# A change to a kernel

A Trainium2 kernel in raw Bass. Each change is traced through the code before it is run; then its result is given, and at the end why.

## The inputs

From the reference program:

~~~python
D_MODEL = 1024
BATCH = 1
SEQ = 1024
DEPTH = 2
CHUNK = 64
N_EVEN = (DEPTH + 1) // 2
N_ODD = DEPTH // 2
D_FF = 4 * D_MODEL
RMS_EPS = 1e-6
RET_WIDTH = D_MODEL // 2
RET_HEADS = 4
RET_HEAD_DIM = RET_WIDTH // RET_HEADS
RET_ROPE_BASE = 10000.0
GN_EPS = 1e-5
POOL_WIDTH = D_MODEL - RET_WIDTH
POOL_WINDOWS = (2, 4, 8, 16)
POOL_GROUPS = len(POOL_WINDOWS)
POOL_GROUP_DIM = POOL_WIDTH // POOL_GROUPS
AB_IN_WIDTH = 4 * RET_WIDTH + POOL_WIDTH
AB_OUT_WIDTH = RET_WIDTH + POOL_WIDTH
ATT_HEADS = 16
ATT_HEAD_DIM = D_MODEL // ATT_HEADS
LEFT_CHUNKS = 8
BAND = (LEFT_CHUNKS + 1) * CHUNK
REL_CLIP = 128
N_REL = 2 * REL_CLIP + 1
NEG_INF = -1e30
kernel_name = "hybrid_retention_pool_chunkattn_trunk"
_drawn_inputs = setup_inputs
def setup_inputs(seed: int = 0) -> dict:
    key = jax.random.key(seed)
    ks = jax.random.split(key, 16)
    f32 = jnp.float32
    def nrm(k, shape, scale):
        return jax.random.normal(k, shape, f32) * scale
    return {
        "x": nrm(ks[0], (BATCH, SEQ, D_MODEL), 1.0),
        "mix_norm": 1.0 + nrm(ks[1], (DEPTH, D_MODEL), 0.05),
        "ffn_norm": 1.0 + nrm(ks[2], (DEPTH, D_MODEL), 0.05),
        "w_ffn_in": nrm(ks[3], (DEPTH, D_MODEL, D_FF), D_MODEL ** -0.5),
        "w_ffn_out": nrm(ks[4], (DEPTH, D_FF, D_MODEL), D_FF ** -0.5),
        "ab_w_in": nrm(ks[5], (N_EVEN, D_MODEL, AB_IN_WIDTH), D_MODEL ** -0.5),
        "ab_gn_gain": 1.0 + nrm(ks[6], (N_EVEN, RET_WIDTH), 0.05),
        "ab_w_pool": nrm(ks[7], (N_EVEN, POOL_GROUPS, POOL_GROUP_DIM, POOL_GROUP_DIM), POOL_GROUP_DIM ** -0.5),
        "ab_pool_scale": 1.0 + nrm(ks[8], (N_EVEN, POOL_WIDTH), 0.1),
        "ab_w_out": nrm(ks[9], (N_EVEN, AB_OUT_WIDTH, D_MODEL), AB_OUT_WIDTH ** -0.5),
        "c_w_qkv": nrm(ks[10], (N_ODD, D_MODEL, 3 * D_MODEL), D_MODEL ** -0.5),
        "c_rel_bias": nrm(ks[11], (N_ODD, ATT_HEADS, N_REL), 0.5),
        "c_w_out": nrm(ks[12], (N_ODD, D_MODEL, D_MODEL), D_MODEL ** -0.5),
        "final_norm": 1.0 + nrm(ks[13], (D_MODEL,), 0.05),
    }
def setup_inputs(seed=0):
    import zlib
    import numpy as np
    out = dict(_drawn_inputs(seed))
    spreads = {}
    factors = {'ab_gn_gain': 2.897, 'c_rel_bias': 2.669}
    for name, (base, spread) in spreads.items():
        noise = np.random.default_rng([zlib.crc32(name.encode()), seed]).standard_normal(out[name].shape)
        drawn = base * np.exp(spread * noise) if base else spread * noise
        out[name] = __import__('jax').numpy.asarray(drawn.astype(out[name].dtype))
    for name, factor in factors.items():
        out[name] = (out[name] * factor).astype(out[name].dtype)
    return out
~~~

## The kernel

This version passes the check below. Parts that the changes do not touch are left out, as marked.

~~~python
from contextlib import ExitStack
import concourse.bass as bass
from concourse import mybir
P = 128
D = 1024
S = 1024
KT = D // P
HALF = 512
FB = 4
RET_HEADS = 4
POOL_WINDOWS = (2, 4, 8, 16)
POOL_GROUPS = len(POOL_WINDOWS)
EDGE = POOL_WINDOWS[-1]
ATT_GROUPS = 8
DH = 64
QT = S // P
BAND = 640
# ... lines 18 to 22 left out
N_OUT0 = 4 * RET_HEADS + POOL_GROUPS
N_MLP0 = N_OUT0 + KT
N_ATT = N_MLP0 + 2 * KT * FB
# ... lines 26 to 31 stand in the diff
C_ID = 0
C_GAIN = C_ID + P
C_GN = C_GAIN + 5 * KT
C_PS = C_GN + RET_HEADS
# ... lines 36 to 41 left out
class Chain:
    def __init__(self, eng, sem):
        self.eng, self.sem, self.base, self.k = eng, sem, 0, 0
    def link(self, ins):
        ins.then_inc(self.sem, 1)
        self.k += 1
        self.eng.wait_ge(self.sem, self.base + self.k)
    def enter(self, i, per):
        outer = (self.base, self.k)
        self.base, self.k = self.base + self.k + i * per, 0
        return outer
    def leave(self, outer, per, count):
        assert self.k == per, (self.k, per)
        self.base, self.k = outer[0], outer[1] + per * count
def trunk_kernel(nc, weights, x_in, small, rot, decay, w_pool, rel, out, spill):
    with ExitStack() as ctx:
        def sb(name, shape, dt=F32):
            return ctx.enter_context(nc.sbuf_tensor(name, shape, dt))
        def sem(name):
            return ctx.enter_context(nc.semaphore(name))
# ... lines 62 to 64 left out
        X = sb("X", [P, KT, S])
        G_hi = sb("G_hi", [P, KT, S], F32R)
        G_lo = sb("G_lo", [P, KT, S], F32R)
        a_at = next_place()
        A_hi = sb("A_hi", [P, KT, S], F32R)
        A_lo = sb("A_lo", [P, KT, S], F32R)
        raw = sb("raw", [P, 2, S])
        W_hi = sb("W_hi", [P, 2, KT, P], F32R)
        W_lo = sb("W_lo", [P, 2, KT, P], F32R)
        R = sb("R", [P, S])
# ... lines 75 to 84 stand in the diff
        PMf = PM[:, :, :].rearrange("p b n -> p (b n)")
        qT, kT, vT, V, gate = X[:, 0, :], X[:, 1, :], X[:, 2, :], X[:, 3, :], X[:, 4, :]
        OT = X[:, 2, :]
        Xf = X[:, :, :].rearrange("p k n -> p (k n)")
        probs = [Xf[:, 5 * S + HALF * i:5 * S + HALF * (i + 1)] for i in range(3)]
        sq_head = X[:, 5, :]
# ... lines 91 to 97 stand in the diff
        Q_s = [alias(f"Q_s{a}", [P, S], F32R, x_at + 4 * S * a) for a in (0, 1)]
        K_s = [alias(f"K_s{a}", [P, S], F32R, x_at + 4 * S * (2 + a)) for a in (0, 1)]
        K_lo = alias("K_lo", [P, S], F32R, x_at + 4 * S * 4)
        VV = alias("VV", [P, QT, 2 * P], F32R, x_at + 4 * S * 5)
        PT = alias("PT", [P, 2, 2, BAND], F32R, t_at + 4 * 2 * BAND)
        B = [alias(f"B{a}", [P, S], F32, a_at + 4 * S * (KT * (a + 1) - 1)) for a in (0, 1)]
        bias = [B[a][:, 0:BAND] for a in (0, 1)]
# ... lines 105 to 108 left out
        O_ps = [PM[:, 2 + a, 0:2 * P] for a in (0, 1)]
        q_in, k_in, v_in = Tf[:, 0:S], Tf[:, 2 * BAND:2 * BAND + S], Tf[:, 2 * BAND + S:2 * BAND + 2 * S]
        raw_landed = [sem("raw_landed0"), sem("raw_landed1")]
# ... lines 112 to 129 stand in the diff
        av_turned, av_hi, av_ready = sem("av_turned"), sem("av_hi"), sem("av_ready")
        b_masked, b_landed, b_ready = sem("b_masked"), sem("b_landed"), sem("b_ready")
        s_done, negm_ready, exp_done, pt_done, pt_hi, pt_ready, o_done, o_free, ot_done = (
            sem("s_done"), sem("negm_ready"), sem("exp_done"), sem("pt_done"), sem("pt_hi"), sem("pt_ready"),
            sem("o_done"), sem("o_free"), sem("ot_done"))
        share_ready = sem("share_ready")
# ... lines 136 to 139 left out
        def _(sp):
            sp.dma_start(raw[:, 0, :], weights[0]).then_inc(raw_landed[0], 16)
            sp.dma_start(raw[:, 1, :], weights[1]).then_inc(raw_landed[1], 16)
            with sp.Fori(1, N_UNITS // 2) as j:
                for s in (0, 1):
                    sp.wait_ge(w_lo, 2 * j + (s - 1))
                    sp.dma_start(raw[:, s:s + 1, :],
                                 weights[bass.ds(2 * j + s, 1)].rearrange("u p n -> p u n")).then_inc(raw_landed[s], 16)
        @block.gpsimd
        def _(pool):
# ... lines 150 to 165 stand in the diff
                pool.dma_start(spill[m], X[:, m, :]).then_inc(spilled, 16)
            pool.wait_ge(spilled, 16 * KT)
            pool.wait_ge(r_ready, 3)
            for a in (0, 1):
                pool.memset(bias[a][0:DH, BAND - DH:BAND], MASKED).then_inc(b_masked, 1)
                pool.memset(bias[a][DH:P, 0:DH], MASKED).then_inc(b_masked, 1)
            def bias_tiles(g):
# ... lines 173 to 175 left out
                pool.wait_ge(b_landed, g * 32 + 32)
                for a in (0, 1):
# ... lines 178 to 184 stand in the diff
            bias_tiles(0)
            with pool.Fori(1, ATT_GROUPS) as g:
                pool.wait_ge(negm_ready, g * (2 * QT))
                bias_tiles(g)
            pool.wait_ge(a_ready, KT * (FB + 2))
            for m in range(KT):
                pool.dma_start(X[:, m, :], spill[m]).then_inc(x_landed[m], 16)
            for m in range(KT):
                pool.wait_ge(y_ready, m + 1)
                pool.dma_start(out[m], X[:, m, :]).then_inc(out_landed, 16)
# ... lines 195 to 227 stand in the diff
                    last = pe.matmul(PM[:, half, :], ones_h[:, :], OT[:, HALF * half:HALF * (half + 1)],
                                     start=True, stop=True)
# ... lines 230 to 248 stand in the diff
                        q0, n, kt = RET_STEPS[y]
                        pe.wait_ge(p_ready, h * N_RET + (y + 1))
                        if kt == 0 and q0:
                            pe.wait_ge(o_evac, 2 * h + 1)
                        end = kt == (3 if q0 < HALF else 7)
                        pe.matmul(PM[:, 3, q0 % HALF:q0 % HALF + n], V[:, P * kt:P * (kt + 1)], probs[y % 3][:, 0:n],
                                  start=(kt == 0), stop=end).then_inc(pv_done, 1)
                    if x < N_RET:
                        q0, n, kt = RET_STEPS[x]
                        pe.matmul(PM[:, x % 3, 0:n], kT[:, P * kt:P * (kt + 1)], qT[:, q0:q0 + n],
                                  start=True, stop=True).then_inc(score_done, 1)
            def pool_product(i):
# ... lines 261 to 270 stand in the diff
                last.then_inc(pool_mm, 1)
            pe.wait_ge(const_landed, 16)
# ... lines 273 to 306 stand in the diff
            def scores(g, tile):
                t, a = tile // 2, tile % 2
# ... lines 309 to 312 left out
                first = tile % 2 if banks == 1 else 0
# ... lines 314 to 320 left out
                for c in range(banks):
                    keys = slice(P * (t + 1) - w + n * c, P * (t + 1) - w + n * (c + 1))
                    last = pe.matmul(PM[:, first + c, 0:n], Q_s[a][own, queries], K_lo[own, keys],
# ... lines 324 to 343 left out
            def attention(g, n):
# ... lines 345 to 349 left out
                for tile in range(2 * QT):
# ... lines 351 to 355 left out
                    for b in range(w // P):
                        last = pe.transpose(turned[a][:, P * b:P * (b + 1)], prob[a][:, P * b:P * (b + 1)], ident)
# ... lines 358 to 365 left out
            def turn_output(g):
                pe.wait_ge(o_free, g * (2 * QT) + 2 * QT)
                for t in range(QT):
                    last = pe.transpose(PMf[:, P * t:P * (t + 1)], O_sb[:, t, :], ident)
                last.then_inc(ot_done, 1)
            def pair_units(g, j, slot):
                for u in range(3):
                    n = slot + u
# ... lines 374 to 383 stand in the diff
                for b in (1, 2):
                    pair_units(2 * i + b, j + 3 * i + 3 * b // 2, 3 * b % 2)
                    attention(2 * i + b, N_ATT + 3 * b + 3 + 6 * i)
            g = ATT_GROUPS - 1
            pair_units(g, j + 3 * g // 2, 3 * g % 2)
            attention(g, N_ATT + 3 * g + 3)
# ... lines 390 to 396 stand in the diff
            def split_w(j, s):
                if isinstance(j, int) and 2 * j + s >= N_UNITS:
                    return
                act.wait_ge(raw_landed[s], 16 * j + 16)
# ... lines 401 to 473 stand in the diff
                    outer = chain.enter(i, per)
                    for s in (0, 1):
                        act.wait_ge(unit_read, n0 + fb * (2 * KT) + 2 * i + (s + 1))
# ... lines 477 to 480 left out
            def mlp(v, n0, fill):
                per = KT
                with act.Fori(0, FB - 1) as fb:
                    outer = chain.enter(fb, per)
# ... lines 485 to 491 left out
            finish_norm(1, N_OUT0 // 2)
            mlp(2, N_MLP0, 1)
            def exp_tile(g, tile):
# ... lines 495 to 501 stand in the diff
                for tile in range(2 * QT):
                    a, w = tile % 2, min(BAND, P * (tile // 2 + 1))
                    act.wait_ge(pt_done, g * (2 * QT) + (tile + 1))
                    act.copy(PT[:, a, 0, 0:w], turned[a][:, 0:w]).then_inc(pt_hi, 1)
                    if tile + 2 < 2 * QT:
                        exp_tile(g, tile + 2)
            def hi_parts(u, g, n):
                act.wait_ge(unit_read, n)
                src, to = (q_in, Q_s) if u == 0 else (k_in, K_s)
# ... lines 511 to 540 left out
        def _(dve):
            chain = Chain(dve, dve_step)
            link = chain.link
            def banks(s):
                return PUf[:, S * s:S * (s + 1)]
            def split_w(j, s):
                if isinstance(j, int) and 2 * j + s >= N_UNITS:
                    return
                dve.wait_ge(w_hi, 2 * j + s + 1)
# ... lines 550 to 564 stand in the diff
                    dve.tensor_copy(R[:, :], T[:, 2, :]).then_inc(ss_added, 1)
                else:
                    dve.wait_ge(ss_added, KT * v + m)
# ... lines 568 to 602 stand in the diff
                ins.then_inc(unit_read, 1)
                dve.wait_ge(unit_read, 2 * j + s + 1)
                dve.tensor_tensor(dst, dst, T[:, 2, :], ALU.add).then_inc(rotated, 1)
            def gn_center(h):
                dve.wait_ge(gn_mean, h + 1)
# ... lines 608 to 636 stand in the diff
                    if x >= 3:
                        dve.wait_ge(pv_done, h * N_RET + (x - 2))
# ... lines 639 to 652 stand in the diff
                    dve.wait_ge(pooled, i)
                tok = X[:, 0, :]
                ins = dve.tensor_tensor(tok, banks(s), R[:, :], ALU.mult)
                ins.then_inc(unit_read, 1)
                dve.wait_ge(unit_read, 2 * j + s + 1)
                cur = tok
                for step in range(i + 1):
                    lag = 1 << step
                    nxt = X[:, 1 if step % 2 == 0 else 3, :]
                    dve.tensor_copy(nxt[:, 0:lag], cur[:, 0:lag])
# ... lines 663 to 668 stand in the diff
                dve.scalar_tensor_tensor(out=y[:, EDGE:S], in0=cur[:, EDGE:S], scalar=1.0 / POOL_WINDOWS[i],
# ... lines 670 to 697 stand in the diff
                src = banks(s) if isinstance(m, int) else banks(s).rearrange("p (o n) -> p o n", o=1)
                return dve.tensor_tensor(x, x, src, ALU.add)
            def finish_norm(v, j0, landed=0):
                for m in range(KT):
                    if landed:
                        dve.wait_ge(x_landed[m], landed)
# ... lines 704 to 710 stand in the diff
                inverse_root(v)
            def mlp_in(n0, fill, fb):
                with dve.Fori(0, KT // 2) as i:
                    for s in (0, 1):
                        j = n0 // 2 + fb * KT + i
                        at = KT * fill + fb * KT + 2 * i + s
# ... lines 717 to 724 left out
            def mlp(v, n0, fill):
# ... lines 726 to 733 left out
                finish_norm(v, (n0 + KT) // 2 + (FB - 1) * KT)
            finish_norm(1, N_OUT0 // 2, landed=32)
            mlp(2, N_MLP0, 1)
# ... lines 737 to 743 stand in the diff
                    dve.wait_ge(o_done, g * (2 * QT) + (tile + 1))
                    link(dve.tensor_scalar(to, of, share, None, ALU.mult))
                else:
                    dve.scalar_tensor_tensor(out=to, in0=of, scalar=share, in1=to, op0=ALU.mult,
                                             op1=ALU.add).then_inc(o_free, 1)
            def biased(g, tile):
                a, w = tile % 2, min(BAND, P * (tile // 2 + 1))
# ... lines 751 to 760 stand in the diff
                                  VV[:, :, 0:P].bitcast(F32), ALU.subtract).then_inc(av_ready, 1)
                for tile in range(2 * QT):
                    a, w = tile % 2, min(BAND, P * (tile // 2 + 1))
# ... lines 764 to 770 stand in the diff
                        output(g, tile - 1, 0)
                        output(g, tile - 1, 1)
                output(g, 2 * QT - 1, 0)
# ... lines 774 to 778 left out
            def pair(g, j, slot):
                def at(u):
# ... lines 781 to 785 left out
                for a in (0, 1):
                    own, other = slice(DH * a, DH * (a + 1)), slice(DH * (1 - a), DH * (2 - a))
                    ins = dve.tensor_tensor(Q_s[a][other, :], q_in[own, :], Q_s[a][own, :].bitcast(F32), ALU.subtract)
# ... lines 789 to 799 left out
                for a in (0, 1):
                    own = slice(DH * a, DH * (a + 1))
                    ins = dve.tensor_tensor(K_lo[own, :], k_in[own, :], K_s[a][own, :].bitcast(F32), ALU.subtract)
# ... lines 803 to 830 left out
def _units(w):
    rows, cols = w.shape[0] // D, w.shape[1] // P
    return w.reshape(rows, KT, P, cols, P).transpose(0, 3, 2, 1, 4).reshape(rows * cols, P, D)
def _tables():
    import numpy as np
    f = np.float32
    half = P // 2
# ... lines 838 to 840 left out
    rot = np.stack([np.concatenate([cos, cos]), np.concatenate([-sin, sin])], 1).astype(f)
# ... lines 842 to 848 left out
def kernel(x, mix_norm, ffn_norm, w_ffn_in, w_ffn_out, ab_w_in, ab_gn_gain, ab_w_pool, ab_pool_scale, ab_w_out,
# ... lines 850 to 857 left out
    ret = RET_HEADS * P
    w_in = ab_w_in[0]
    turned = np.concatenate([np.arange(0, P, 2), np.arange(1, P, 2)])
    parts = []
    for h in range(RET_HEADS):
# ... lines 863 to 869 stand in the diff
            parts.append(_units(w_ffn_out[layer][fb * D:(fb + 1) * D]))
# ... lines 871 to 876 left out
    rot, decay, cnt = _tables()
# ... lines 878 to 901 left out
~~~

## The check

Each version is built for the chip and then run in the instruction-level simulator with its race detector on. The run must end, and the outputs must be finite and agree with the reference within bounds. A version can fail by a data race, a semaphore race, a deadlock, NaN or inf, wrong values, a read of memory that it has not written, or a refusal by the build. The simulator fills memory that was never written with NaN and refuses most reads of bytes that still belong to an earlier tile.

## Change 1, to the kernel above

~~~diff
--- before.py
+++ after.py
@@ -26,6 +26,10 @@
 N_OUT1 = N_ATT + 3 * ATT_GROUPS
 N_MLP1 = N_OUT1 + KT
 N_UNITS = N_MLP1 + 2 * KT * FB
+def head_pair(h):
+    return 0 if isinstance(h, int) and h == 0 else 2 * h + POOL_GROUPS // 2
+def head_tile(h):
+    return 0 if isinstance(h, int) and h == 0 else h + POOL_GROUPS
 RET_STEPS = [(max(HALF * half, P * j), HALF * (half + 1) - max(HALF * half, P * j), j)
              for half in (0, 1) for j in range(4 * (half + 1))]
 N_RET = len(RET_STEPS)
@@ -75,10 +79,11 @@
         t_at = next_place()
         T = sb("T", [P, 4, S])
         C = sb("C", [P, C_ALL])
-        ones_d = sb("ones_d", [P, P])
         ones_h = sb("ones_h", [P, P])
+        root = sb("root", [P, 4 * QT])
         eps = sb("eps", [P, 2])
-        row = sb("row", [P, 6 * 16])
+        row = sb("row", [P, 3 * 2 * QT + 1])
+        WP = sb("WP", [P, POOL_GROUPS * P])
         PU = ctx.enter_context(nc.psum_tensor("PU", [P, 4, HALF], F32))
         PM = ctx.enter_context(nc.psum_tensor("PM", [P, 4, HALF], F32))
         PUf = PU[:, :, :].rearrange("p b n -> p (b n)")
@@ -91,7 +96,6 @@
         dec = X[:, 7, :]
         cosR, sinR = T[:, 0, :], T[:, 1, :]
         O_sb = X[:, 7, :].rearrange("p (t f) -> p t f", t=QT)
-        WP = X[:, 4, :]
         ident = C[:, C_ID:C_ID + P]
         def alias(name, shape, dt, offset):
             return nc.alloc_sbuf_tensor_at(name, shape, dt, offset=offset)
@@ -112,18 +116,20 @@
         w_hi, w_lo = sem("w_hi"), sem("w_lo")
         unit_done = sem("unit_done")
         unit_read = sem("unit_read")
-        g_src, g_hi, g_ready = sem("g_src"), sem("g_hi"), sem("g_ready")
+        g_hi, g_ready = sem("g_hi"), sem("g_ready")
         a_src, a_hi, a_ready = sem("a_src"), sem("a_hi"), sem("a_ready")
         sq_ready, ss_added = sem("sq_ready"), sem("ss_added")
-        stat_done, sd_ready, r_ready = sem("stat_done"), sem("sd_ready"), sem("r_ready")
+        stat_done, sd_ready, inv_ready, spread_done, r_ready = (
+            sem("stat_done"), sem("sd_ready"), sem("inv_ready"), sem("spread_done"), sem("r_ready"))
         x_landed = [sem(f"x_landed{m}") for m in range(KT)]
         const_landed, const_set = sem("const_landed"), sem("const_set")
         rot_landed, dec_landed, wp_landed = sem("rot_landed"), sem("dec_landed"), sem("wp_landed")
         rotated, v_turned, v_ready = sem("rotated"), sem("v_turned"), sem("v_ready")
         gate_exp = sem("gate_exp")
         score_done, p_ready, pv_done, o_evac = sem("score_done"), sem("p_ready"), sem("pv_done"), sem("o_evac")
-        gn_mean, gn_centered, gn_sq, gn_var, gn_sd = (sem("gn_mean"), sem("gn_centered"), sem("gn_sq"),
-                                                      sem("gn_var"), sem("gn_sd"))
+        gn_mean, gn_centered, gn_sq, gn_var, gn_sd, gn_inv, gn_spread = (
+            sem("gn_mean"), sem("gn_centered"), sem("gn_sq"), sem("gn_var"), sem("gn_sd"), sem("gn_inv"),
+            sem("gn_spread"))
         pooled, pool_mm = sem("pooled"), sem("pool_mm")
         spilled = sem("spilled")
         qk_hi, qk_ready = sem("qk_hi"), sem("qk_ready")
@@ -150,16 +156,19 @@
             pool.dma_start(C[:, :], small).then_inc(const_landed, 16)
             for m in range(KT):
                 pool.dma_start(X[:, m, :], x_in[m]).then_inc(x_landed[m], 16)
+            pool.dma_start(T[:, 0:2, :], rot).then_inc(rot_landed, 16)
+            pool.dma_start(WP[:, :], w_pool).then_inc(wp_landed, 16)
             pool.wait_ge(r_ready, 1)
-            pool.dma_start(T[:, 0:2, :], rot).then_inc(rot_landed, 16)
             pool.dma_start(dec, decay[0]).then_inc(dec_landed, 16)
+            pool.wait_ge(pool_mm, POOL_GROUPS)
             with pool.Fori(1, RET_HEADS) as h:
                 pool.wait_ge(p_ready, h * N_RET)
                 pool.dma_start(X[:, 7:8, :], decay[bass.ds(h, 1)].rearrange("h p n -> p h n")).then_inc(dec_landed, 16)
-            pool.wait_ge(a_src, RET_HEADS)
-            pool.dma_start(WP[:, 0:POOL_GROUPS * P], w_pool).then_inc(wp_landed, 16)
+            pool.wait_ge(pv_done, RET_HEADS * N_RET)
+            for m in (0, 1, 3, 6, 7):
+                pool.dma_start(X[:, m, :], x_in[m]).then_inc(x_landed[m], 16)
             pool.wait_ge(a_ready, KT)
-            for m in range(KT):
+            for m in (2, 4, 5):
                 pool.dma_start(X[:, m, :], x_in[m]).then_inc(x_landed[m], 16)
             for m in range(KT):
                 pool.wait_ge(unit_read, N_ATT - KT + m + 1)
@@ -178,7 +187,7 @@
                     for rows, first, end in ((slice(0, DH), 0, BAND - DH), (slice(DH, P), DH, BAND)):
                         near = rel_t[a][rows, REL - (end - (BAND - REL)):REL][:, ::-1]
                         far = rel_t[a][rows, REL - 1:REL].to_broadcast([DH, BAND - REL - first])
-                        zero = row[rows, 94:95]
+                        zero = row[rows, 48:49]
                         for to, of in ((slice(BAND - REL, end), near), (slice(first, BAND - REL), far)):
                             pool.tensor_tensor(bias[a][rows, to], of, zero.to_broadcast([DH, to.stop - to.start]),
                                                ALU.add).then_inc(b_ready, 1)
@@ -195,33 +204,50 @@
             pool.wait_ge(out_landed, 16 * KT)
         @block.tensor
         def _(pe):
-            def unit(j, s, hi, lo, ready=None, base=0, between=None):
-                pe.wait_ge(w_lo, 2 * j + s + 1)
-                if not (isinstance(j, int) and j == 0):
-                    pe.wait_ge(unit_read, 2 * j + s - 1)
-                for k in range(KT):
+            def tiles(j, s, hi, lo, ks, ready=None, base=0):
+                for k in ks:
                     if ready is not None:
                         pe.wait_ge(ready, base + k + 1)
-                    if between is not None and k == KT - 2:
-                        between()
                     for n, (w, x) in enumerate(((W_hi, hi), (W_hi, lo), (W_lo, hi))):
                         for half in (0, 1):
                             last = pe.matmul(PU[:, 2 * s + half, :], w[:, s, k, :],
                                              x[:, k, HALF * half:HALF * (half + 1)],
                                              start=(k == 0 and n == 0), stop=(k == KT - 1 and n == 2))
+                return last
+            def enter_unit(j, s):
+                pe.wait_ge(w_lo, 2 * j + s + 1)
+                if not (isinstance(j, int) and j == 0):
+                    pe.wait_ge(unit_read, 2 * j + s - 1)
+            def unit(j, s, hi, lo, ready=None, base=0, between=None, tile=KT - 2):
+                enter_unit(j, s)
+                if between is not None:
+                    tiles(j, s, hi, lo, range(tile), ready, base)
+                    between()
+                last = tiles(j, s, hi, lo, range(tile if between is not None else 0, KT), ready, base)
                 last.then_inc(unit_done, 1)
-            def phase(j0, hi, lo, ready, base, pairs=KT // 2):
+            def phase(j0, hi, lo, ready, base, norm=None, pairs=KT // 2):
                 unit(j0, 0, hi, lo, ready, base)
-                unit(j0, 1, hi, lo)
+                if norm is not None:
+                    norm_sums(norm)
+                unit(j0, 1, hi, lo, between=None if norm is None else (lambda: spread(norm)), tile=3)
                 with pe.Fori(1, pairs) as i:
                     for s in (0, 1):
                         unit(j0 + i, s, hi, lo)
-            def mean_of_squares(v):
+            def sums(to, of):
+                for c in range(QT):
+                    last = pe.matmul(to[:, c:c + 1], of[:, P * c:P * (c + 1)], ones_h[:, 0:1], start=True, stop=True)
+                return last
+            def spread_out(to, cols):
+                for c in range(QT):
+                    last = pe.matmul(to[:, P * c:P * (c + 1)], root[:, cols + c:cols + c + 1].to_broadcast([P, P]),
+                                     ident, start=True, stop=True)
+                return last
+            def norm_sums(v):
                 pe.wait_ge(ss_added, KT * (v + 1))
-                for half in (0, 1):
-                    last = pe.matmul(PM[:, half, :], ones_d[:, :], R[:, HALF * half:HALF * (half + 1)],
-                                     start=True, stop=True)
-                last.then_inc(stat_done, 1)
+                sums(PM[:, 0, :], R).then_inc(stat_done, 1)
+            def spread(v):
+                pe.wait_ge(inv_ready, v + 1)
+                spread_out(PMf[:, 0:S], QT).then_inc(spread_done, 1)
             def group_mean(h):
                 pe.wait_ge(o_evac, 2 * h + 2)
                 for half in (0, 1):
@@ -230,19 +256,19 @@
                 last.then_inc(gn_mean, 1)
             def group_var(h):
                 pe.wait_ge(gn_sq, h + 1)
-                for half in (0, 1):
-                    last = pe.matmul(PM[:, 2 + half, :], ones_h[:, :], sq_head[:, HALF * half:HALF * (half + 1)],
-                                     start=True, stop=True)
-                last.then_inc(gn_var, 1)
+                sums(PM[:, 2, :], sq_head).then_inc(gn_var, 1)
+            def group_spread(h):
+                pe.wait_ge(gn_inv, h + 1)
+                spread_out(PMf[:, S:2 * S], 3 * QT).then_inc(gn_spread, 1)
             def retention(h, first):
-                pe.wait_ge(unit_read, 4 * h + 3)
+                pe.wait_ge(unit_read, 2 * head_pair(h) + 3)
                 for c in range(QT):
                     last = pe.transpose(PMf[:, P * c:P * (c + 1)], vT[:, P * c:P * (c + 1)], ident)
                 last.then_inc(v_turned, 1)
                 pe.wait_ge(v_ready, h + 1)
                 pe.wait_ge(rotated, 2 * h + 2)
                 if not first:
-                    pe.wait_ge(gn_sd, h)
+                    pe.wait_ge(a_src, h + POOL_GROUPS)
                 for x in range(N_RET + 3):
                     if x >= 3:
                         y = x - 3
@@ -261,10 +287,8 @@
                 if i == 0:
                     pe.wait_ge(wp_landed, 16)
                 pe.wait_ge(pooled, i + 1)
-                if i == 1:
-                    pe.wait_ge(gn_sd, RET_HEADS)
-                if i >= 2:
-                    pe.wait_ge(a_src, RET_HEADS + i - 1)
+                if i >= 1:
+                    pe.wait_ge(a_src, i)
                 for half in (0, 1):
                     last = pe.matmul(PM[:, 2 * (i % 2) + half, :], WP[:, P * i:P * (i + 1)],
                                      X[:, 6 + i % 2, HALF * half:HALF * (half + 1)], start=True, stop=True)
@@ -273,34 +297,56 @@
             pe.wait_ge(const_set, 1)
             for s in (0, 1):
                 unit(0, s, G_hi, G_lo, g_ready if s == 0 else None)
-                if s == 0:
-                    mean_of_squares(0)
+            norm_sums(0)
+            spread(0)
             for s in (0, 1):
                 unit(1, s, G_hi, G_lo)
             retention(0, True)
-            with pe.Fori(1, RET_HEADS) as h:
-                unit(2 * h, 0, G_hi, G_lo)
-                group_mean(h - 1)
-                unit(2 * h, 1, G_hi, G_lo)
-                group_var(h - 1)
-                unit(2 * h + 1, 0, G_hi, G_lo)
-                unit(2 * h + 1, 1, G_hi, G_lo)
-                retention(h, False)
-            j = 2 * RET_HEADS
+            j = head_pair(0) + 2
             unit(j, 0, G_hi, G_lo)
-            group_mean(RET_HEADS - 1)
+            group_mean(0)
             unit(j, 1, G_hi, G_lo)
-            group_var(RET_HEADS - 1)
+            group_var(0)
+            unit(j + 1, 0, G_hi, G_lo, between=lambda: group_spread(0))
             pool_product(0)
-            unit(j + 1, 0, G_hi, G_lo)
             pool_product(1)
             unit(j + 1, 1, G_hi, G_lo)
             pool_product(2)
+            j = head_pair(1)
+            unit(j, 0, G_hi, G_lo)
             pool_product(3)
-            phase(N_OUT0 // 2, A_hi, A_lo, a_ready, 0)
+            unit(j, 1, G_hi, G_lo)
+            for s in (0, 1):
+                unit(j + 1, s, G_hi, G_lo)
+            retention(1, False)
+            with pe.Fori(2, RET_HEADS) as h:
+                j = head_pair(h)
+                unit(j, 0, G_hi, G_lo)
+                group_mean(h - 1)
+                unit(j, 1, G_hi, G_lo)
+                group_var(h - 1)
+                unit(j + 1, 0, G_hi, G_lo, between=lambda: group_spread(h - 1))
+                unit(j + 1, 1, G_hi, G_lo)
+                retention(h, False)
+            j, last_head = N_OUT0 // 2, RET_HEADS - 1
+            enter_unit(j, 0)
+            tiles(j, 0, A_hi, A_lo, range(1), a_ready)
+            group_mean(last_head)
+            tiles(j, 0, A_hi, A_lo, range(1, 4), a_ready)
+            group_var(last_head)
+            tiles(j, 0, A_hi, A_lo, range(4, KT - 1), a_ready)
+            group_spread(last_head)
+            enter_unit(j, 1)
+            tiles(j, 1, A_hi, A_lo, range(KT - 3))
+            tiles(j, 0, A_hi, A_lo, range(KT - 1, KT), a_ready).then_inc(unit_done, 1)
+            tiles(j, 1, A_hi, A_lo, range(KT - 3, KT)).then_inc(unit_done, 1)
+            with pe.Fori(1, KT // 2) as i:
+                for s in (0, 1):
+                    unit(j + i, s, A_hi, A_lo)
             def mlp(v, n0, fill):
-                mean_of_squares(v)
-                with pe.Fori(0, FB) as fb:
+                phase(n0 // 2, G_hi, G_lo, g_ready, KT * v, norm=v)
+                phase((n0 + KT) // 2, A_hi, A_lo, a_ready, KT * fill)
+                with pe.Fori(1, FB) as fb:
                     phase(n0 // 2 + fb * KT, G_hi, G_lo, g_ready, KT * v)
                     phase((n0 + KT) // 2 + fb * KT, A_hi, A_lo, a_ready, KT * fill + fb * KT)
             mlp(1, N_MLP0, 1)
@@ -374,10 +420,10 @@
                     unit(j + n // 2, n % 2, G_hi, G_lo, between=(lambda: first_scores(g)) if u == 2 else None)
                     if u == 0:
                         turn_output(g - 1)
-            mean_of_squares(2)
             j = N_ATT // 2
             unit(j, 0, G_hi, G_lo, g_ready, 2 * KT)
-            unit(j, 1, G_hi, G_lo)
+            norm_sums(2)
+            unit(j, 1, G_hi, G_lo, between=lambda: spread(2), tile=3)
             unit(j + 1, 0, G_hi, G_lo, between=lambda: first_scores(0))
             attention(0, N_ATT + 3)
             with pe.Fori(0, ATT_GROUPS // 2 - 1) as i:
@@ -390,7 +436,8 @@
             turn_output(g)
             phase(N_OUT1 // 2, A_hi, A_lo, a_ready, KT * (FB + 1))
             mlp(3, N_MLP1, FB + 2)
-            mean_of_squares(4)
+            norm_sums(4)
+            spread(4)
         @block.scalar
         def _(act):
             chain = Chain(act, act_step)
@@ -401,73 +448,100 @@
                 if not (isinstance(j, int) and j == 0):
                     act.wait_ge(unit_done, 2 * j + s - 1)
                 act.copy(W_hi[:, s, :, :].rearrange("p k n -> p (k n)"), raw[:, s, :]).then_inc(w_hi, 1)
-            def split_g(v, m):
-                act.wait_ge(g_src, KT * v + m + 1)
-                act.copy(G_hi[:, m, :], T[:, m % 2, :]).then_inc(g_hi, 1)
+            def split_g(v, m, ready, count):
+                at = C_GAIN + KT * v + m
+                act.wait_ge(ready, count)
+                act.activation(G_hi[:, m, :], X[:, m, :], ACT.Copy, scale=C[:, at:at + 1]).then_inc(g_hi, 1)
             def square_x(v, m):
                 if m >= 2:
                     act.wait_ge(ss_added, KT * v + m - 1)
                 act.activation(T[:, 2 + m % 2, :], X[:, m, :], ACT.Square).then_inc(sq_ready, 1)
-            def root(v):
+            def norm_root(v):
                 act.wait_ge(stat_done, v + 1)
-                act.activation(R[:, :], PMf[:, 0:S], ACT.Sqrt, bias=eps[:, 0:1]).then_inc(sd_ready, 1)
+                act.activation(root[:, 0:QT], PM[:, 0, 0:QT], ACT.Sqrt, bias=eps[:, 0:1],
+                               scale=P / D).then_inc(sd_ready, 1)
+            def norm_scale(v):
+                act.wait_ge(spread_done, v + 1)
+                act.copy(R[:, :], PMf[:, 0:S]).then_inc(r_ready, 1)
             def split_a(at, src, m):
                 act.wait_ge(a_src, at + 1)
                 act.copy(A_hi[:, m, :], src).then_inc(a_hi, 1)
             split_w(0, 0)
+            act.wait_ge(const_landed, 16)
+            act.wait_ge(const_set, 1)
             for m in range(KT):
-                split_g(0, m)
+                split_g(0, m, x_landed[m], 16)
                 if m == 1:
                     split_w(0, 1)
-            act.wait_ge(const_set, 1)
             for m in range(KT):
                 square_x(0, m)
-            root(0)
+            split_w(1, 0)
+            norm_root(0)
+            norm_scale(0)
             def gn_square(h):
                 act.wait_ge(gn_centered, h + 1)
                 act.activation(sq_head, OT, ACT.Square).then_inc(gn_sq, 1)
             def gn_root(h):
                 act.wait_ge(gn_var, h + 1)
-                act.activation(T[:, 3, :], PMf[:, S:2 * S], ACT.Sqrt, bias=eps[:, 1:2]).then_inc(gn_sd, 1)
-                act.wait_ge(a_src, h + 1)
-                act.copy(A_hi[:, bass.ds(h, 1), :], T[:, 3:4, :]).then_inc(a_hi, 1)
-            def head(h, first):
-                split_w(2 * h + 1, 0)
-                if not first:
-                    gn_square(h - 1)
-                split_w(2 * h + 1, 1)
-                if not first:
-                    gn_root(h - 1)
-                split_w(2 * h + 2, 0)
-                split_w(2 * h + 2, 1)
+                act.activation(root[:, 2 * QT:3 * QT], PM[:, 2, 0:QT], ACT.Sqrt, bias=eps[:, 1:2]).then_inc(gn_sd, 1)
+            def gn_split(h):
+                at = head_tile(h)
+                act.wait_ge(a_src, at + 1)
+                act.copy(A_hi[:, bass.ds(at, 1), :], T[:, 3:4, :]).then_inc(a_hi, 1)
+            def head_end(h):
+                j = head_pair(h)
                 act.wait_ge(v_turned, h + 1)
                 act.copy(V, PMf[:, 0:S]).then_inc(v_ready, 1)
-                act.wait_ge(unit_read, 4 * h + 4)
-                act.activation(T[:, 3, :], gate, ACT.Exp, scale=-1.0).then_inc(gate_exp, 1)
+                act.wait_ge(unit_read, 2 * j + 4)
+                act.activation(T[:, 3, :], gate, ACT.Sigmoid).then_inc(gate_exp, 1)
                 for half in (0, 1):
                     act.wait_ge(pv_done, h * N_RET + (4 if half == 0 else N_RET))
                     act.copy(OT[:, HALF * half:HALF * (half + 1)], PM[:, 3, :]).then_inc(o_evac, 1)
-            head(0, True)
-            with act.Fori(1, RET_HEADS) as h:
-                head(h, False)
-            j = 2 * RET_HEADS
+            split_w(1, 1)
+            for s in (0, 1):
+                split_w(2, s)
+            head_end(0)
+            j = head_pair(0) + 2
             split_w(j + 1, 0)
+            gn_square(0)
+            split_w(j + 1, 1)
+            gn_root(0)
+            gn_split(0)
+            split_w(j + 2, 0)
+            split_a(1, T[:, 2, :], 1)
+            split_a(2, T[:, 2, :], 2)
+            split_w(j + 2, 1)
+            split_a(3, T[:, 2, :], 3)
+            j = head_pair(1)
+            split_w(j + 1, 0)
+            split_a(4, T[:, 2, :], 4)
+            split_w(j + 1, 1)
+            split_w(j + 2, 0)
+            split_w(j + 2, 1)
+            head_end(1)
+            with act.Fori(2, RET_HEADS) as h:
+                j = head_pair(h)
+                split_w(j + 1, 0)
+                gn_square(h - 1)
+                split_w(j + 1, 1)
+                gn_root(h - 1)
+                gn_split(h - 1)
+                split_w(j + 2, 0)
+                split_w(j + 2, 1)
+                head_end(h)
             gn_square(RET_HEADS - 1)
-            split_w(j + 1, 1)
             gn_root(RET_HEADS - 1)
-            for i in range(POOL_GROUPS):
-                if i < 2:
-                    split_w(j + 2, i)
-                split_a(RET_HEADS + i, T[:, 2, :], RET_HEADS + i)
+            gn_split(RET_HEADS - 1)
             def finish_norm(v, j0):
                 for m in range(KT):
                     split_w(j0 + 1 + m // 2, m % 2)
                     if v < 4:
-                        split_g(v, m)
+                        split_g(v, m, unit_read, 2 * j0 + m + 1)
                     else:
                         act.wait_ge(unit_read, 2 * j0 + m + 1)
                     square_x(v, m)
-                root(v)
+                norm_root(v)
+                norm_scale(v)
             def mlp_in(n0, fill, fb):
                 per = 2
                 with act.Fori(0, KT // 2) as i:
@@ -495,7 +569,7 @@
                 a, w = tile % 2, min(BAND, P * (tile // 2 + 1))
                 act.wait_ge(negm_ready, g * (2 * QT) + (tile + 1))
                 act.activation(prob[a][:, 0:w], prob[a][:, 0:w], ACT.Exp, scale=-1.0,
-                               bias=row[:, 16 + tile:17 + tile], accum_out=row[:, 32 + tile:33 + tile]).then_inc(exp_done, 1)
+                               bias=row[:, tile:tile + 1], accum_out=row[:, 16 + tile:17 + tile]).then_inc(exp_done, 1)
             def attention(g):
                 act.wait_ge(av_turned, g + 1)
                 act.copy(VV[:, :, 0:P], PMf[:, S:2 * S].rearrange("p (k n) -> p k n", k=QT)).then_inc(av_hi, 1)
@@ -550,15 +624,12 @@
                 dve.tensor_tensor(W_lo[:, s, :, :].rearrange("p k n -> p (k n)"), raw[:, s, :],
                                   W_hi[:, s, :, :].rearrange("p k n -> p (k n)").bitcast(F32),
                                   ALU.subtract).then_inc(w_lo, 1)
-            def scale_g(v, m):
+            def split_g(v, m):
                 at = C_GAIN + KT * v + m
-                if m >= 2:
-                    dve.wait_ge(g_ready, KT * v + m - 1)
-                dve.tensor_scalar(T[:, m % 2, :], X[:, m, :], C[:, at:at + 1], None, ALU.mult).then_inc(g_src, 1)
-            def split_g(v, m):
                 dve.wait_ge(g_hi, KT * v + m + 1)
-                dve.tensor_tensor(G_lo[:, m, :], T[:, m % 2, :], G_hi[:, m, :].bitcast(F32),
-                                  ALU.subtract).then_inc(g_ready, 1)
+                dve.scalar_tensor_tensor(out=G_lo[:, m, :], in0=X[:, m, :], scalar=C[:, at:at + 1],
+                                         in1=G_hi[:, m, :].bitcast(F32), op0=ALU.mult,
+                                         op1=ALU.subtract).then_inc(g_ready, 1)
             def add_squares(v, m):
                 dve.wait_ge(sq_ready, KT * v + m + 1)
                 if m == 0:
@@ -568,35 +639,31 @@
                     dve.tensor_tensor(R[:, :], R[:, :], T[:, 2 + m % 2, :], ALU.add).then_inc(ss_added, 1)
             def inverse_root(v):
                 dve.wait_ge(sd_ready, v + 1)
-                dve.reciprocal(R[:, :], R[:, :]).then_inc(r_ready, 1)
+                dve.reciprocal(root[:, QT:2 * QT], root[:, 0:QT]).then_inc(inv_ready, 1)
                 dve.wait_ge(r_ready, v + 1)
             def done(j, s):
                 dve.wait_ge(unit_done, 2 * j + s + 1)
-            dve.memset(ones_d[:, :], 1.0 / D)
             dve.memset(ones_h[:, :], 1.0 / P)
-            dve.memset(row[:, 94:95], 0.0)
+            dve.memset(row[:, 48:49], 0.0)
             dve.memset(eps[:, 0:1], RMS_EPS)
             dve.memset(eps[:, 1:2], GN_EPS).then_inc(const_set, 1)
             dve.wait_ge(const_landed, 16)
             split_w(0, 0)
-            for m in range(KT + 1):
-                if m < KT:
-                    dve.wait_ge(x_landed[m], 16)
-                    scale_g(0, m)
-                if m >= 1:
-                    split_g(0, m - 1)
-                if m == 2:
+            for m in range(KT):
+                split_g(0, m)
+                if m == 1:
                     split_w(0, 1)
             for m in range(KT):
                 add_squares(0, m)
+            split_w(1, 0)
             inverse_root(0)
             dve.wait_ge(rot_landed, 16)
             link(dve.tensor_tensor(cosR, cosR, R[:, :], ALU.mult))
             link(dve.tensor_tensor(sinR, sinR, R[:, :], ALU.mult))
-            def rotate(j, s, dst):
+            def rotate(j, s, dst, before):
                 done(j, s)
-                if not (isinstance(j, int) and j + s == 0):
-                    dve.wait_ge(rotated, j + s)
+                if not (isinstance(before, int) and before == 0):
+                    dve.wait_ge(rotated, before)
                 dve.tensor_tensor(dst, banks(s), cosR, ALU.mult)
                 dve.tensor_tensor(T[0:64, 2, :], banks(s)[64:128], sinR[0:64], ALU.mult)
                 ins = dve.tensor_tensor(T[64:128, 2, :], banks(s)[0:64], sinR[64:128], ALU.mult)
@@ -608,29 +675,35 @@
                 dve.tensor_tensor(OT, OT, PMf[:, 0:S], ALU.subtract).then_inc(gn_centered, 1)
             def gn_scale(h):
                 dve.wait_ge(gn_sd, h + 1)
-                link(dve.reciprocal(T[:, 3, :], T[:, 3, :]))
-                link(dve.tensor_tensor(T[:, 3, :], T[:, 3, :], OT, ALU.mult))
+                dve.reciprocal(root[:, 3 * QT:4 * QT], root[:, 2 * QT:3 * QT]).then_inc(gn_inv, 1)
+                dve.wait_ge(gn_spread, h + 1)
+                link(dve.tensor_tensor(T[:, 3, :], PMf[:, S:2 * S], OT, ALU.mult))
                 gain = C[:, C_GN + h:C_GN + h + 1] if isinstance(h, int) else C[:, bass.ds(h + C_GN, 1)]
                 dve.scalar_tensor_tensor(out=T[:, 3, :], in0=T[:, 3, :], scalar=gain, in1=gate, op0=ALU.mult,
                                          op1=ALU.mult).then_inc(a_src, 1)
-                dve.wait_ge(a_hi, h + 1)
-                dve.tensor_tensor(A_lo[:, bass.ds(h, 1), :], T[:, 3:4, :], A_hi[:, bass.ds(h, 1), :].bitcast(F32),
+                at = head_tile(h)
+                dve.wait_ge(a_hi, at + 1)
+                dve.tensor_tensor(A_lo[:, bass.ds(at, 1), :], T[:, 3:4, :], A_hi[:, bass.ds(at, 1), :].bitcast(F32),
                                   ALU.subtract).then_inc(a_ready, 1)
-            def head(h, first):
-                rotate(2 * h, 0, qT)
-                split_w(2 * h + 1, 0)
-                if not first:
+            def head(h, norm=True):
+                j = head_pair(h)
+                rotate(j, 0, qT, 2 * h)
+                if not (isinstance(h, int) and h == 0):
+                    split_w(j + 1, 0)
+                if norm:
                     gn_center(h - 1)
-                rotate(2 * h, 1, kT)
-                split_w(2 * h + 1, 1)
-                if not first:
+                if isinstance(h, int) and h == 1:
+                    pool_scale(3)
+                rotate(j, 1, kT, 2 * h + 1)
+                split_w(j + 1, 1)
+                if norm:
                     gn_scale(h - 1)
-                done(2 * h + 1, 0)
+                done(j + 1, 0)
                 dve.tensor_tensor(vT, banks(0), R[:, :], ALU.mult).then_inc(unit_read, 1)
-                split_w(2 * h + 2, 0)
-                done(2 * h + 1, 1)
+                split_w(j + 2, 0)
+                done(j + 1, 1)
                 dve.tensor_tensor(gate, banks(1), R[:, :], ALU.mult).then_inc(unit_read, 1)
-                split_w(2 * h + 2, 1)
+                split_w(j + 2, 1)
                 dve.wait_ge(dec_landed, 16 * h + 16)
                 for x, (q0, n, kt) in enumerate(RET_STEPS):
                     dve.wait_ge(score_done, h * N_RET + (x + 1))
@@ -639,14 +712,7 @@
                     dve.tensor_tensor(probs[x % 3][:, 0:n], PM[:, x % 3, 0:n],
                                       dec[:, q0 - P * kt:q0 - P * kt + n], ALU.mult).then_inc(p_ready, 1)
                 dve.wait_ge(gate_exp, h + 1)
-                link(dve.tensor_scalar(T[:, 3, :], T[:, 3, :], 1.0, None, ALU.add))
-                link(dve.reciprocal(T[:, 3, :], T[:, 3, :]))
-                link(dve.tensor_tensor(gate, gate, T[:, 3, :], ALU.mult))
-            head(0, True)
-            with dve.Fori(1, RET_HEADS) as h:
-                outer = chain.enter(h - 1, 5)
-                head(h, False)
-                chain.leave(outer, 5, RET_HEADS - 1)
+                dve.tensor_tensor(gate, gate, T[:, 3, :], ALU.mult)
             def pool_window(j, s, i):
                 done(j, s)
                 if i:
@@ -663,6 +729,8 @@
                     link(dve.tensor_tensor(nxt[:, lag:S], cur[:, lag:S], cur[:, 0:S - lag], ALU.add))
                     cur = nxt
                 y = X[:, 6 + i % 2, :]
+                if i >= 2:
+                    dve.wait_ge(pool_mm, i - 1)
                 cnt = C[:, C_CNT + EDGE * i:C_CNT + EDGE * (i + 1)]
                 link(dve.tensor_tensor(y[:, 0:EDGE], cur[:, 0:EDGE], cnt, ALU.mult))
                 dve.tensor_tensor(y[:, 0:EDGE], y[:, 0:EDGE], tok[:, 0:EDGE], ALU.subtract)
@@ -670,28 +738,34 @@
                                          in1=tok[:, EDGE:S], op0=ALU.mult, op1=ALU.subtract).then_inc(pooled, 1)
             def pool_scale(i):
                 dve.wait_ge(pool_mm, i + 1)
-                dve.wait_ge(a_ready, RET_HEADS + i)
+                dve.wait_ge(a_ready, i + 1)
                 dve.tensor_scalar(T[:, 2, :], PMf[:, S * (i % 2):S * (i % 2 + 1)], C[:, C_PS + i:C_PS + i + 1],
                                   None, ALU.mult).then_inc(a_src, 1)
-                at = RET_HEADS + i
-                dve.wait_ge(a_hi, at + 1)
-                dve.tensor_tensor(A_lo[:, at, :], T[:, 2, :], A_hi[:, at, :].bitcast(F32),
+                dve.wait_ge(a_hi, i + 2)
+                dve.tensor_tensor(A_lo[:, i + 1, :], T[:, 2, :], A_hi[:, i + 1, :].bitcast(F32),
                                   ALU.subtract).then_inc(a_ready, 1)
-            j = 2 * RET_HEADS
+            head(0, norm=False)
+            j = head_pair(0) + 2
             pool_window(j, 0, 0)
             split_w(j + 1, 0)
-            gn_center(RET_HEADS - 1)
+            gn_center(0)
             pool_window(j, 1, 1)
             split_w(j + 1, 1)
-            gn_scale(RET_HEADS - 1)
+            gn_scale(0)
             pool_window(j + 1, 0, 2)
             split_w(j + 2, 0)
             pool_scale(0)
+            pool_scale(1)
             pool_window(j + 1, 1, 3)
             split_w(j + 2, 1)
-            pool_scale(1)
             pool_scale(2)
-            pool_scale(3)
+            head(1, norm=False)
+            with dve.Fori(2, RET_HEADS) as h:
+                outer = chain.enter(h - 2, 1)
+                head(h)
+                chain.leave(outer, 1, RET_HEADS - 2)
+            gn_center(RET_HEADS - 1)
+            gn_scale(RET_HEADS - 1)
             def add_unit(j, s, m):
                 done(j, s)
                 x = X[:, m, :] if isinstance(m, int) else X[:, bass.ds(m, 1), :]
@@ -704,7 +778,6 @@
                     add_unit(j0 + m // 2, m % 2, m).then_inc(unit_read, 1)
                     dve.wait_ge(unit_read, 2 * j0 + m + 1)
                     if v < 4:
-                        scale_g(v, m)
                         split_g(v, m)
                     split_w(j0 + 1 + m // 2, m % 2)
                     add_squares(v, m)
@@ -737,7 +810,7 @@
             dve.wait_ge(spilled, 16 * KT)
             def output(g, tile, part):
                 t, a = tile // 2, tile % 2
-                to, share = O_sb[:, t, DH * a:DH * (a + 1)], row[:, 48 + tile:49 + tile]
+                to, share = O_sb[:, t, DH * a:DH * (a + 1)], row[:, 32 + tile:33 + tile]
                 of = O_ps[a][:, P * part + DH * a:P * part + DH * (a + 1)]
                 if part == 0:
                     dve.wait_ge(share_ready, g * (2 * QT) + (tile + 1))
@@ -751,10 +824,10 @@
                 banks = 2 if w > HALF else 1
                 first = tile % 2 if banks == 1 else 0
                 dve.wait_ge(s_done, g * (2 * QT) + (tile + 1))
-                dve.memset(row[:, 64 + tile:65 + tile], 0.0)
+                dve.memset(row[:, 32 + tile:33 + tile], 0.0)
                 two = [x.rearrange("p (c n) -> p c n", c=banks) for x in (prob[a][:, 0:w], bias[a][:, BAND - w:BAND])]
                 dve.tensor_tensor_reduce(two[0], PM[:, first:first + banks, 0:w // banks], two[1], -1.0,
-                                         3.0e38, ALU.add, ALU.min, row[:, 16 + tile:17 + tile]).then_inc(negm_ready, 1)
+                                         3.0e38, ALU.add, ALU.min, row[:, tile:tile + 1]).then_inc(negm_ready, 1)
             def attention(g):
                 dve.wait_ge(av_hi, g + 1)
                 dve.tensor_tensor(VV[:, :, P:2 * P], PMf[:, S:2 * S].rearrange("p (k n) -> p k n", k=QT),
@@ -764,7 +837,7 @@
                     if tile + 2 < 2 * QT:
                         biased(g, tile + 2)
                     dve.wait_ge(pt_hi, g * (2 * QT) + (tile + 1))
-                    dve.reciprocal(row[:, 48 + tile:49 + tile], row[:, 32 + tile:33 + tile]).then_inc(share_ready, 1)
+                    dve.reciprocal(row[:, 32 + tile:33 + tile], row[:, 16 + tile:17 + tile]).then_inc(share_ready, 1)
                     dve.tensor_tensor(PT[:, a, 1, 0:w], turned[a][:, 0:w], PT[:, a, 0, 0:w].bitcast(F32),
                                       ALU.subtract).then_inc(pt_ready, 1)
                     if tile:
@@ -863,7 +936,10 @@
         for part in range(4):
             w = w_in[:, part * ret + h * P:part * ret + (h + 1) * P]
             parts.append(_units(w[:, turned] if part < 2 else w))
-    parts += [_units(w_in[:, 4 * ret:]), _units(ab_w_out[0])]
+        if h == 0:
+            parts.append(_units(w_in[:, 4 * ret:]))
+    made = [0, *range(RET_HEADS, RET_HEADS + POOL_GROUPS), *range(1, RET_HEADS)]
+    parts.append(_units(ab_w_out[0].reshape(KT, P, D)[made].reshape(D, D)))
     def mlp(layer):
         for fb in range(FB):
             parts.append(_units(w_ffn_in[layer][:, fb * D:(fb + 1) * D]))
~~~

### Trace

Step 1. Hunks in order.
- `head_pair`, `head_tile`: unit pairs and A tiles are renumbered.
- `ones_d` goes; `root` [P,32] and `WP` [P,512] come; `row` shrinks to 49 columns.
- `WP` leaves X[:,4].
- `g_src` goes; `inv_ready`, `spread_done`, `gn_inv`, `gn_spread` come.
- Pool queue: `rot` and `WP` load early, `decay` waits on `pool_mm`, the x reload is split in two.
- The bias zero moves to column 48.
- PE: `unit` is split, `sums`/`spread_out` are added, PM banks 0-3 are touched, pool groups follow head 0, and the last head runs inside the output units.
- ACT: `split_g` reads X, small roots, `Sigmoid`, new order.
- DVE: fused `split_g`, small reciprocals, new order, chain of 1 per trip.
- `row` columns are renumbered; host weights are permuted.

Step 2. Numbering. Head 0 holds units 0-3, pool 4-7, heads 1-3 start at pairs 4, 6, 8. `N_OUT0`=20 is pair 10, and head 3 ends at pair 9. Host parts append the pool columns after h=0, the same order. A tiles: head 0 to 0, pool to 1-4, heads 1-3 to 5-7. `made` = [0,4,5,6,7,1,2,3] permutes the output rows alike. These agree.

Step 3. Space. X 32768, G 65536, A 65536, raw 8192, W 16384, R 4096, T 16384 sum to 208896 bytes. The usable space is about 208 KiB, leaving just under 4,000. `ones_h` 512, `root` 128, `eps` 8, `row` 196, `WP` 2048 make 2892. C reaches 128+40+4+4+64 = 240 columns, 960 bytes, if `C_CNT` follows `C_PS` and ends it (those lines are left out). Total 3852, about 3904 with 32-byte rounding. It fits by under 200 bytes.

Step 4. Norm arithmetic. `sums` puts `of` stationary and a [128,1] column of 1/P moving, so column c holds token sums/128. `scale=P / D` gives the mean over 1024. The reciprocal goes to root[8:16]; `spread_out(.., QT)` multiplies a broadcast column by `ident`, giving value n in column n on every partition. Group norm uses 16:24 and 24:32 with the 1/128 mean. Each `start=True` clears bits, not data, as the Trainium skill's PSUM page states, so the eight columns survive; none accumulates. All operands are F32 in SBUF with outputs in PSUM.

Step 5. Does anything read X too early in `split_g`? v=0: ACT waits `x_landed[m]`, DVE waits `g_hi`. v≥1: ACT waits `unit_read, 2 * j0 + m + 1`, incremented by the add into X[m]. That count also proves the previous G readers on PE finished, since matmuls complete in program order. For v=2, X is overwritten by Q_s only after R exists, which follows every square and split. No early read is left.

Step 6. Start-up. `rot` enters T[0:2]; splits no longer use those tiles and squares use T[2:4]. ACT's `split_w(1,0)` waits `unit_done` 1; unit 0 needs only `g_ready` 8. PE then runs unit 1, `norm_sums(0)` (ss_added 8), `spread(0)` (inv_ready 1). DVE's `split_w(1,0)` waits `w_hi` 3, before `inverse_root`. No cycle. `dec` loads after `r_ready` 1, set by ACT after all X[7] reads.

Step 7. Pool section, by values. PE: unit 4, `group_mean(0)`, unit 5 (w_lo 6, unit_read 4), `group_var(0)` (gn_sq 1). Unit 6 pauses at tile 6 for `gn_inv` 1; DVE reaches that reciprocal after window 1 and `split_w(3,1)`, both fed by unit 5. Then product 0 needs pooled 1, product 1 needs a_src 1, unit 7 runs, product 2 needs a_src 2. DVE: window 2 (unit 6, pool_mm 1), scale 0 (a_hi 2), scale 1 (pool_mm 2, a_hi 3), window 3 (unit 7, pool_mm 2), scale 2 (pool_mm 3), then `rotate(4,0)` on unit 8, `split_w(5,0)`, scale 3 (pool_mm 4). ACT's sequence of splits 1, 2, `split_w(4,1)`, 3, `split_w(5,0)`, 4 matches. All advance.

Step 8. PM banks there. Can product 0 overwrite banks 0,1 before `gn_center(0)` reads them? `pooled` 1 does not order that, but `group_var(0)` already made PE wait `gn_sq` 1, which follows `gn_centered`. Product 1 writes 2,3 after a_src 1, past the gn_scale read. Products 2 and 3 wait a_src 2 and 3. `retention(1)` waits unit_read 11 for banks 0,1 and a_src 5 before the rest; h=2 takes 6, h=3 takes 7.

Step 9. X tiles. Window 0 writes X6, X1 after unit 4, so PE's head-0 PV reads are over. X7 as `y` follows DVE's own last `dec` read; the next decay DMA waits `pool_mm` 4. OT (X2) and gate (X4) stay untouched by the windows. `rotate(4,0,qT)` rewrites X0: window 3 had finished, since scale 2's `a_hi` wait follows a later DVE completion.

Step 10. T2 is shared by `rotate` and `pool_scale(3)`. Scale 3 writes after rotate waited on `unit_read` and issued its reader; no wait covers that last read-before-write. The engine is in-order, the reader starts first and streams ahead, and scale 3 then waits `pool_mm` 4 and `a_ready` 4, which may already hold. It is a same-engine write after read; ScalarE/VectorE queues are strict FIFO. The printed code has another such case, `T[0:64, 2, :]` rewritten after A_lo's read in the tail of scales. The danger described by the skill's VectorE page is read-after-write, so this is residual risk only.

Step 11. Unlinked gate multiply, a real same-engine read-after-write candidate. Its reader is `gn_scale`. For head 0 the self-wait on `unit_read` in window 0 lies between; for heads 1, 2 the one in `rotate`; for head 3 `gn_centered` to `gn_sd`. Each later completion covers it.

Step 12. Loops. `chain.enter(h - 2, 1)`: head(h) makes one link, in `gn_scale`; `leave(.., 1, 2)` fits. For h=3 PE enters unit (9,0) on w_lo 19, before DVE waits `gn_spread` 3.

Step 13. Tail. Unit (10,0) takes tiles 0, 1-3, 4-6 against a_ready 1..7; `group_spread(3)` needs gn_inv 4. Unit (10,1) waits unit_read 20 and starts in PU banks 2,3. Tile 7 waits a_ready 8, then both increments follow in order. `pv_done` 48 frees X0, 1, 3, 6, 7; X2, 4, 5 wait a_ready 8; `finish_norm` waits 32 on each. Sound.

Step 14. MLP: `finish_norm` splits weights through (j0+4,1), so the first two units can run before R; spread at tile 3 waits inv_ready, fed by `norm_sums` ahead of it. PM 0,1 have no other user then.

Step 15. `row`: negm 0-15, sums 16-31, share 32-47, zero 48. The memset on 32+tile precedes that tile's reciprocal by a cross-engine round trip and follows the previous group's use by a whole group. No overlap.

Step 16. No fault is established. The riskiest new access is product 0 onto banks 0,1, closed by `pe.wait_ge(gn_sq, h + 1)` in `group_var`. Residual doubts are the tight space, the T2 rewrite and builder rules for the broadcast stationary operand. The forecast is a pass.

Verdict before the run: it passes the check (chance of passing: 82 in 100).

### Result

The version failed with a data race.

~~~text
RaceCondition: Single-core race (core 0)
WRITE(T) without proper synchronization with prior op READ(T) which is DVE instruction #103, but this WRITE is only synchronized with DVE instructions through #102.
Prior Instruction I-7217 : DVE TensorTensor wait:S[a_hi]>=4 out=[dt.float32r@A_lo_set+3072:[[8192, 128], [1, 1024]]] in=[dt.float32@T_set+2048:[[4096, 128], [1, 1024]], dt.float32@A_hi_set+3072:[[8192, 128], [1, 1024]]] op=AluOpType.subtract  update:S[a_ready]++1
Current Instruction I-7221 : DVE TensorTensor out=[dt.float32@T_set+2048:[[4096, 64], [1, 1024]]] in=[dt.float32@PU_set+131072:[[2048, 64], [1, 1024]], dt.float32@T_set+1024:[[4096, 64], [1, 1024]]] op=AluOpType.mult 
~~~

## Trying a fix

The message sets a DVE write of `T[0:64, 2, :]` against DVE #103, which reads tile 2 of T, writes `A_lo` tile 3, waits `a_hi` 4 and increments `a_ready`. That reader is the tail of `pool_scale(2)`; the writer is `rotate` in `head(1, norm=False)`, now placed directly behind it. `rotate` waits on `unit_done` and `rotated` 2, neither of which covers the reader's completion. The reader raises `a_ready` to 4 (head 0, then scales 0 to 2), so a wait for 4 is needed between them. Step 10 excused two neighbours of the same kind around `pool_scale(3)`: it rewrites the tile after the first rotate's add, which raises `rotated` to 3, and the second rotate rewrites it after the reader that raises `a_ready` to 5. Both need waits too.

~~~diff
--- before.py
+++ after.py
@@ -694,5 +694,7 @@
                     gn_center(h - 1)
                 if isinstance(h, int) and h == 1:
+                    dve.wait_ge(rotated, 2 * h + 1)
                     pool_scale(3)
+                    dve.wait_ge(a_ready, POOL_GROUPS + 1)
                 rotate(j, 1, kT, 2 * h + 1)
                 split_w(j + 1, 1)
@@ -760,4 +762,5 @@
             split_w(j + 2, 1)
             pool_scale(2)
+            dve.wait_ge(a_ready, POOL_GROUPS)
             head(1, norm=False)
             with dve.Fori(2, RET_HEADS) as h:
~~~

Each wait names the increment of the last DVE reader of `T[:, 2, :]`, so all three rewrites are ordered. Those increments come from DVE instructions already issued, so no cycle arises, and no semaphore count or byte of space changes. Other reused tiles, `T[:, 3, :]`, X0, X1 and the gate, have later self-waits or cross-engine waits between their uses. The remaining risk is a fault further on, in the norm or `row` code beside left-out lines. Chance of passing: 84 in 100.

The patched version passed the check.

The run confirms that the three waits together remove the reported race; it was not run on a chip. The patch cures the missing order, by holding DVE at three points until an earlier DVE read has completed; the reordering stays. The two waits around `pool_scale(3)` were not tested alone. Step 10 did not excuse "two neighbours of the same kind around `pool_scale(3)`": it names one there, and leaves the place of the other open.

## Why change 1 failed

The rule is the message's: a DVE write needs a wait or an explicit drain covering an earlier DVE instruction's read of the same bytes. Before the change all rotations preceded all pool scales, so each routine's own wait sufficed, with the windows' `unit_read` waits in between.

Chip harm is unclear: the PSUM page gives strict FIFO queues; the VectorE page gives a drain, measures only stale read-after-write, and lets an instruction that is not held start earlier. By that page's model of held instructions the reported write is held until the reader has finished: its PSUM input starts at partition 64, and the instruction before it read PSUM from partition 0. The write in `pool_scale(3)` has no such change of quadrant.

The trace in hindsight. The forecast was wrong at step 10. It examined rotate followed by `pool_scale(3)`, found that "no wait covers that last read-before-write", and then closed the matter as "residual risk only", on strict FIFO. It also mentioned `T[0:64, 2, :]` rewritten after A_lo's read, which fits the reported pair, but left it under the same excuse. If "the printed code" there means the kernel before the change, the remark is false: no rotation followed a pool scale in it. FIFO issue was taken as enough for a checker that demands a completion wait or an explicit drain.

The printed code pointed the other way. `rotate` carries `dve.wait_ge(rotated, before)`, whose value for every later rotation is the previous rotation's last read of T2, and `pool_scale` carries `dve.wait_ge(a_ready, i + 1)`, which from scale 1 on covers the previous scale's last read of T2.

Step 7 listed the new sequence scale 2, `rotate(4,0)`, scale 3 correctly, and checked it only for progress. The patched version puts a wait at each of these two boundaries, and one between scale 3 and the second rotate.

To carry over. When a reorder interleaves two routines that share a scratch slice, check at each new boundary, in both directions, that a wait covers the other routine's last read, even on one in-order engine. A wait that counts only the routine's own earlier calls does not do this.
